# PEER expert dots: the last slot group of the second token block moves from TensorE transposes to VectorE, with semaphore counts rebased and the start of the add phase reordered

A Trainium2 kernel in raw Bass, reviewed for correctness before it was run.

## The reference

~~~python
import math
import jax, jax.numpy as jnp
from jax import lax
import numpy as np
D_MODEL = 2048
BATCH = 1
SEQ = 256
DEPTH = 2
CHUNK = 64
N_A = DEPTH // 2
N_B = DEPTH - N_A
CONV_WIDTH = 31
SB_HEADS = 16
SB_HEAD_DIM = D_MODEL // SB_HEADS
Q_BLOCK = 128
PEER_HEADS = 8
N_KEYS = 128
N_EXPERTS = N_KEYS * N_KEYS
PEER_TOPK = 16
D_QUERY = 256
D_QHALF = D_QUERY // 2
TOKEN_BLOCK = 128
ALPHA = (2.0 * DEPTH) ** 0.25
DEEPNORM_BETA = (8.0 * DEPTH) ** -0.25
LN_EPS = 1e-5
kernel_name = "yoco_conformer_stickbreaking_peer"
def layer_norm(x, g, b):
    xf = x.astype(jnp.float32)
    mu = jnp.mean(xf, axis=-1, keepdims=True)
    var = jnp.mean(jnp.square(xf - mu), axis=-1, keepdims=True)
    y = (xf - mu) * lax.rsqrt(var + LN_EPS)
    return (y * g + b).astype(x.dtype)
def conformer_conv(x, w_in, b_in, w_dw, b_dw, ln_g, ln_b, w_out, b_out):
    h = x @ w_in + b_in
    a, gate = jnp.split(h, 2, axis=-1)
    h = a * jax.nn.sigmoid(gate)
    h = lax.conv_general_dilated(
        h, w_dw.astype(h.dtype), window_strides=(1,), padding=[(CONV_WIDTH - 1, 0)],
        dimension_numbers=("NWC", "WIO", "NWC"), feature_group_count=D_MODEL) + b_dw
    h = layer_norm(h, ln_g, ln_b)
    h = jax.nn.swish(h)
    return h @ w_out + b_out
def split_heads(t):
    b, s, _ = t.shape
    return t.reshape(b, s, SB_HEADS, SB_HEAD_DIM).transpose(0, 2, 1, 3)
def stick_breaking_attention(q, k, v):
    seq = q.shape[2]
    scale = SB_HEAD_DIM ** -0.5
    outs = []
    for blk in range(seq // Q_BLOCK):
        t0, t1 = blk * Q_BLOCK, (blk + 1) * Q_BLOCK
        qb = q[:, :, t0:t1]
        kb = k[:, :, :t1]
        vb = v[:, :, :t1]
        z = jnp.einsum("bhtd,bhsd->bhts", qb, kb,
                       preferred_element_type=jnp.float32) * scale
        t_idx = t0 + jnp.arange(Q_BLOCK)[:, None]
        s_idx = jnp.arange(t1)[None, :]
        mask = s_idx < t_idx
        log_one_minus = jnp.where(mask, jax.nn.log_sigmoid(-z), 0.0)
        log_rest = lax.cumsum(log_one_minus, axis=3, reverse=True) - log_one_minus
        att = jnp.where(mask, jnp.exp(jax.nn.log_sigmoid(z) + log_rest), 0.0)
        outs.append(jnp.einsum("bhts,bhsd->bhtd", att.astype(vb.dtype), vb))
    return jnp.concatenate(outs, axis=2)
def peer(x, w_q, sub_keys, u_tab, v_tab):
    b, s, d = x.shape
    n_tok = b * s
    xt = x.reshape(n_tok, d)
    q = (xt @ w_q).reshape(n_tok, PEER_HEADS, 2, D_QHALF)
    sc = jnp.einsum("thcd,hckd->thck", q, sub_keys,
                    preferred_element_type=jnp.float32)
    top_s, top_i = lax.top_k(sc, PEER_TOPK)
    cand_s = (top_s[:, :, 0, :, None] + top_s[:, :, 1, None, :]).reshape(
        n_tok, PEER_HEADS, PEER_TOPK * PEER_TOPK)
    cand_e = (top_i[:, :, 0, :, None] * N_KEYS + top_i[:, :, 1, None, :]).reshape(
        n_tok, PEER_HEADS, PEER_TOPK * PEER_TOPK)
    best_s, best_j = lax.top_k(cand_s, PEER_TOPK)
    experts = jnp.take_along_axis(cand_e, best_j, axis=-1)
    gates = jax.nn.softmax(best_s, axis=-1).astype(x.dtype)
    n_blk = n_tok // TOKEN_BLOCK
    def block_fn(args):
        xb, eb, gb = args
        u = u_tab[eb]
        h = jnp.einsum("thkd,td->thk", u, xb)
        coef = gb * jax.nn.gelu(h, approximate=False)
        return jnp.einsum("thk,thkd->td", coef, v_tab[eb])
    out = lax.map(block_fn, (xt.reshape(n_blk, TOKEN_BLOCK, d),
                             experts.reshape(n_blk, TOKEN_BLOCK, PEER_HEADS, PEER_TOPK),
                             gates.reshape(n_blk, TOKEN_BLOCK, PEER_HEADS, PEER_TOPK)))
    return out.reshape(b, s, d)
def setup_inputs(seed: int = 0) -> dict:
    key = jax.random.key(seed)
    ks = jax.random.split(key, 20)
    D = D_MODEL
    f32 = jnp.float32
    nrm = lambda k, shape, scale: jax.random.normal(k, shape, f32) * scale
    return {
        "x": jax.random.normal(ks[0], (BATCH, SEQ, D), f32),
        "conv_w_in": nrm(ks[1], (N_A, D, 2 * D), D ** -0.5),
        "conv_b_in": nrm(ks[2], (N_A, 2 * D), 0.02),
        "conv_w_dw": nrm(ks[3], (N_A, CONV_WIDTH, 1, D), CONV_WIDTH ** -0.5),
        "conv_b_dw": nrm(ks[4], (N_A, D), 0.02),
        "conv_ln_g": 1.0 + nrm(ks[5], (N_A, D), 0.02),
        "conv_ln_b": nrm(ks[6], (N_A, D), 0.02),
        "conv_w_out": nrm(ks[7], (N_A, D, D), D ** -0.5 * DEEPNORM_BETA),
        "conv_b_out": nrm(ks[8], (N_A, D), 0.02),
        "attn_w_kv": jnp.concatenate([
            nrm(ks[9], (D, D), D ** -0.5),
            nrm(ks[10], (D, D), D ** -0.5 * DEEPNORM_BETA)], axis=1),
        "attn_w_q": nrm(ks[11], (N_B, D, D), D ** -0.5),
        "attn_w_o": nrm(ks[12], (N_B, D, D), D ** -0.5 * DEEPNORM_BETA),
        "peer_w_q": nrm(ks[13], (DEPTH, D, PEER_HEADS * D_QUERY), D ** -0.5),
        "peer_sub_keys": nrm(ks[14], (DEPTH, PEER_HEADS, 2, N_KEYS, D_QHALF), D_QHALF ** -0.5),
        "peer_u": nrm(ks[15], (DEPTH, N_EXPERTS, D), D ** -0.5),
        "peer_v": nrm(ks[16], (DEPTH, N_EXPERTS, D), DEEPNORM_BETA),
        "ln_g": 1.0 + nrm(ks[17], (DEPTH, 2, D), 0.02),
        "ln_b": nrm(ks[18], (DEPTH, 2, D), 0.02),
    }
def reference(x, conv_w_in, conv_b_in, conv_w_dw, conv_b_dw, conv_ln_g, conv_ln_b,
              conv_w_out, conv_b_out, attn_w_kv, attn_w_q, attn_w_o,
              peer_w_q, peer_sub_keys, peer_u, peer_v, ln_g, ln_b):
    k_shared = None
    v_shared = None
    for i in range(DEPTH):
        if i < N_A:
            y = conformer_conv(x, conv_w_in[i], conv_b_in[i], conv_w_dw[i], conv_b_dw[i],
                               conv_ln_g[i], conv_ln_b[i], conv_w_out[i], conv_b_out[i])
        else:
            j = i - N_A
            q = split_heads(x @ attn_w_q[j])
            o = stick_breaking_attention(q, k_shared, v_shared)
            b, _, s, _ = o.shape
            y = o.transpose(0, 2, 1, 3).reshape(b, s, D_MODEL) @ attn_w_o[j]
        x = layer_norm(ALPHA * x + y, ln_g[i, 0], ln_b[i, 0])
        x = layer_norm(ALPHA * x + peer(x, peer_w_q[i], peer_sub_keys[i], peer_u[i], peer_v[i]),
                       ln_g[i, 1], ln_b[i, 1])
        if i == N_A - 1:
            kv = x @ attn_w_kv
            k_part, v_part = jnp.split(kv, 2, axis=-1)
            k_shared = split_heads(k_part)
            v_shared = split_heads(v_part)
    return x
_drawn_inputs = setup_inputs
def setup_inputs(seed=0):
    import zlib
    import numpy as np
    out = dict(_drawn_inputs(seed))
    spreads = {}
    factors = {}
    for name, (base, spread) in spreads.items():
        noise = np.random.default_rng([zlib.crc32(name.encode()), seed]).standard_normal(out[name].shape)
        drawn = base * np.exp(spread * noise) if base else spread * noise
        out[name] = __import__('jax').numpy.asarray(drawn.astype(out[name].dtype))
    for name, factor in factors.items():
        out[name] = (out[name] * factor).astype(out[name].dtype)
    return out
~~~

## The kernel before

This version passed the check below.

Parts that the change does not touch are left out, as marked.

~~~python
from contextlib import ExitStack
import concourse.bass as bass
from concourse import mybir
F32 = mybir.dt.float32
F32R = mybir.dt.float32r
U32 = mybir.dt.uint32
F8 = mybir.dt.float8e4
ALU = mybir.AluOpType
ACT = mybir.ActivationFunctionType
AX_X = mybir.AxisListType.X
P = 128
LN_EPS = 1e-5
TOPK = 16
RING = 4
U_RING = 8
TURNED = (0, 4)
G_RING = 6
D_RING = 4
BATCH = 4
SETS = 4
PAIR = 2
FIRST_ADDS = 32
OPEN_GATHERS = 48
LAST = 6
DOUBLE = 2
OPEN_TILES = 2
LN_STEPS = 13
LN_HEAD = 9
HEAD_STEPS = 31
PART_LOGITS = 1
PART_INDEX = 15
PART_STEPS = 18
PILOT = 4
CH_DIVIDED = (7, 9, 11, 13)
EARLY_HEADS = 4
def build(nc, x, conv_w_in, conv_b_in, conv_w_dw, conv_b_dw, conv_ln_g, conv_ln_b, conv_w_out, conv_b_out,
          attn_w_kv, attn_w_q, attn_w_o, peer_w_q, peer_sub_keys, peer_u, peer_v, ln_g, ln_b, out):
    _, S, D = x.shape
    KC = D // P
    TB = S // P
    W = conv_w_dw.shape[1]
    PAD = W - 1
    HEADS = D // P
    LAYERS, PH, _, NKEY, DQ = peer_sub_keys.shape
    HC = PH * 2
    NEXP = peer_u.shape[1]
    SLOTS = PH * TOPK
    GROUPS = SLOTS // U_RING
    DOTTED = [s for s in range(U_RING) if s not in TURNED]
    NT, ND = len(TURNED), len(DOTTED)
    HALF = D // 2
    TILES = TB * SLOTS
    ADDS = TILES - LAST // TB
    BATCHES = P // BATCH
    ROUNDS = P // (SETS * PAIR)
    LOOP_ADDS = TILES // G_RING // 2 * 2 * G_RING
    V_COPIES = (LOOP_ADDS - OPEN_GATHERS) // G_RING
    ALPHA = (2.0 * LAYERS) ** 0.25
    SCALE = float(P) ** -0.5
    def head_at(h):
        return HEAD_STEPS * h + (PART_STEPS if h >= EARLY_HEADS else 0)
    def part_at(tb, half):
        n = 2 * tb + half
        return HEAD_STEPS * (PH if n else EARLY_HEADS) + PART_STEPS * n
    Q = D // 512
    PANELS = 8
    assert TB == 2 and KC == 16 and Q == 4 and NKEY == P and DQ == P and HC == KC
    P_OUT, P_WQ = 2 * PANELS, [3 * PANELS, 8 * PANELS]
    P_K, P_V, P_Q, P_O = 4 * PANELS, 5 * PANELS, 6 * PANELS, 7 * PANELS
    HALVES = 2 * PANELS
    CHUNK_STEPS = W + 2
    def first_half(n):
        return 2 * (n - P_OUT)
    IN_HALVES = 2 * P_OUT
    U_OUT, U_WQ = first_half(P_OUT), [first_half(n) for n in P_WQ]
    U_K, U_V, U_Q, U_O = first_half(P_K), first_half(P_V), first_half(P_Q), first_half(P_O)
    TOKEN_MAJOR = (range(U_OUT, U_OUT + HALVES), range(U_V, U_V + HALVES), range(U_O, U_O + HALVES))
    with ExitStack() as ctx:
        def sb(name, shape, dt=F32):
            return ctx.enter_context(nc.sbuf_tensor(name, shape, dt))
        def sem(name):
            return ctx.enter_context(nc.semaphore(name))
        ps = ctx.enter_context(nc.psum_tensor("ps", [P, 8, 512], F32))
# ... lines 84 to 98 left out
        NB_IN = 2 * KC
# ... lines 100 to 177 left out
        AW = S + P
# ... lines 179 to 255 left out
        def buffer_free(u):
            return max(IN_HALVES, IN_HALVES + u - 1)
        def u_tile(s):
            m = (s + U_RING - OPEN_TILES) % U_RING
            return ring[:, m // 2, (m % 2) * D:(m % 2 + 1) * D]
        def first_tile(s):
            return ln_rows[:, s, :] if s < OPEN_TILES else u_tile(s)
        def first_row(s):
            return open_row[s] if s < OPEN_TILES else u_row[s]
        def row_at(layer, tb, s):
            return ((layer * TB + tb) * GROUPS + 1 - (layer + 1 if s < OPEN_TILES else 0)) * 16
        def first_at(layer, s):
            return (layer + 1) * 16 if s < OPEN_TILES else row_at(layer, 0, s)
        def turned_banks(h):
            return ps[:, Q + 2 * h:Q + 2 * h + 2, :].rearrange("p a (b c) -> p (a b) c", c=P)
        def add_tile(k):
            if k < 4:
                return work[:, 16384 + k * HALF:16384 + (k + 1) * HALF]
# ... lines 274 to 285 left out
            return work[:, 2 * HALF + j * P:2 * HALF + (j + 1) * P]
        def dense_bank(tb, q):
            return Q * tb + q
        def coef_bank(tb):
            return (Q + 2) * tb
        def mix_bank(tb, b):
            return 2 * tb + b
        def adds_by(r):
            return 2 * (r + 1) + (r + 1) % 2
        def add_sum(tb):
            return ps[:, Q * tb:Q * tb + Q // 2, :].rearrange("p a b -> p (a b)")
        def tap_at(c):
            return (c + 2) * CHUNK_STEPS if c < KC // 2 else (KC // 2 + 2) * CHUNK_STEPS + (c - KC // 2) * (CHUNK_STEPS - 1)
        block = ctx.enter_context(nc.Block())
        @block.sync
        def _(sp):
            for tb in range(TB):
                sp.dma_start(x_tok[:, tb, :], x[0, tb * P:(tb + 1) * P, :]).then_inc(x_loaded, 16)
            def by_columns(w):
# ... lines 305 to 323 left out
            RT = W * KC // 4
# ... lines 325 to 329 left out
            with sp.Fori(1, 2 * PANELS // RING) as i:
                for s in range(RING):
                    sp.wait_ge(proj, 2 * RING * i + (2 * s - 2 * RING + (2 if s % 2 else 3)))
                    sp.dma_start(panel_chan(s), by_columns(w_in)[:, :, bass.ds(i * 512 + ((s % 2) * D + (s // 2) * 256), 256)]) \
                      .then_inc(panel[s], 16)
            def load_split(w, n, p, token_major=False, col=0):
                local = n - P_OUT
                if local < 2:
# ... lines 338 to 345 left out
            for p in range(PANELS):
                load_split(conv_w_out[0], P_OUT + p, p, True)
                if p == 1:
                    load_rows(0)
            for p in range(PANELS):
                load_split(peer_w_q[0], P_WQ[0] + p, p)
            def load_v(layer):
                rows = peer_v[layer]
                full = NKEY // D_RING - 1
                sp.wait_ge(u_used, (layer * TB * GROUPS + 1) * ND + 1)
                sp.wait_ge(u_turned, (layer * TB * GROUPS + 1) * 2 * NT + 2)
                for k in range(D_RING):
                    weighed = layer * ROUNDS * SETS // 2 + (k + 1) * (ROUNDS // D_RING) * SETS // 2
                    sp.wait_ge(set_weighed, weighed)
                    sp.wait_ge(set_weighed_pool, weighed)
                    sp.wait_ge(d_used, layer * NKEY + k + 1)
                    sp.dma_start(all_v[:, k, :], rows[k * P:(k + 1) * P, HALF:D]).then_inc(v_all[k], 16)
                with sp.Fori(1, full) as i:
                    for k in range(D_RING):
                        sp.wait_ge(d_used, i * D_RING + (layer * NKEY + k + 1))
# ... lines 366 to 374 left out
            load_v(0)
            sp.wait_ge(g_used, G_RING + ADDS - 1)
            for p in range(PANELS):
                load_split(attn_w_kv, P_K + p, p)
# ... lines 379 to 398 left out
        def _(pool):
            pool.memset(ones[:, :], 1.0).then_inc(consts, 1)
            pool.memset(mean_ones, 1.0 / D).then_inc(consts, 1)
            pool.memset(pilot_ones, 1.0 / (PILOT * P)).then_inc(consts, 1)
            pool.iota(iota_i, pattern=[[1, P]], base=0, channel_multiplier=0).then_inc(consts, 1)
            pool.wait_ge(consts, 4)
            pool.affine_select(ident[:, :], ones[:, :], pattern=[[-1, P]], base=0, channel_multiplier=1,
# ... lines 406 to 411 left out
            pool.wait_ge(consts, 8)
            pool.tensor_scalar(alpha_ident[:, :], ident[:, :], ALPHA, None, ALU.mult).then_inc(consts, 1)
            def split_half(u):
                pool.wait_ge(w_rounded, u + 1)
# ... lines 416 to 424 left out
            for layer in range(LAYERS):
                pool.wait_ge(w_split, U_WQ[layer])
                def copy_numbers(half, tb, slots, copies):
                    pool.tensor_copy(index_now[:, half, :], index[:, tb, slots]).then_inc(index_copied, 1)
                    pool.wait_ge(index_copied, copies)
                    pool.sem_inc(pool_tick, 1)
                def issue(tile, half, s, landed_in):
                    pool.indirect_dma_start(
                        tile, None, u_tab, bass.IndirectOffsetOnAxis(ap=index_now[:, half, s:s + 1], axis=0)).then_inc(landed_in, 16)
                def gather_tile(half, s, turns, uses):
                    if s in TURNED:
                        pool.wait_ge(u_turned, turns + (2 * TURNED.index(s) + 2))
                    else:
                        pool.wait_ge(u_used, uses + (DOTTED.index(s) + 1))
                    pool.sem_inc(pool_tick, 1)
                    issue(u_tile(s), half, s, u_row[s])
                def gather_group(tb, group, half, i=None, first=0):
                    n = (layer * TB + tb) * GROUPS + group
                    copies = layer * (TB * GROUPS + V_COPIES) + tb * GROUPS + group + 1
                    slot = group * U_RING
                    if i is None:
                        copy_numbers(half, tb, slice(slot, slot + U_RING), copies)
                    else:
                        copy_numbers(half, tb, bass.ds(i * (2 * U_RING) + slot, U_RING), i * 2 + copies)
                    for s in range(first):
                        issue(u_tile(s), half, s, u_row[s])
                    for s in range(first, U_RING):
                        gather_tile(half, s, n * (2 * NT) if i is None else i * (4 * NT) + n * (2 * NT),
                                    n * ND if i is None else i * (2 * ND) + n * ND)
                for u in range(HALVES):
                    split_half(U_WQ[layer] + u)
                    if u == HALVES - 3:
                        pool.wait_ge(route[layer], part_at(0, 0) + PART_INDEX)
                        copy_numbers(0, 0, slice(0, U_RING), layer * (TB * GROUPS + V_COPIES) + 1)
                        for s in range(2):
                            issue(first_tile(s), 0, s, first_row(s))
                    if u == HALVES - 2:
                        pool.wait_ge(w_split, U_WQ[layer] + HALVES - 2)
# ... lines 463 to 480 left out
                opened = OPEN_GATHERS // G_RING
                copied = layer * (TB * GROUPS + V_COPIES) + TB * GROUPS - opened
                def gather_add(n):
                    pool.wait_ge(g_used, layer * ADDS + n + 1)
                    pool.indirect_dma_start(
                        add_tile(n % G_RING), None, v_tab,
                        bass.IndirectOffsetOnAxis(ap=index_v[:, n % TB, n // TB:n // TB + 1], axis=0)).then_inc(g_row[n % G_RING], 16)
                for n in range(G_RING):
                    if n == 2:
                        pool.wait_ge(h_steps, 2 + 2 * NT * GROUPS * TB * (layer + 1))
                    gather_add(n)
                pool.wait_ge(slot_taken, layer * TB + 2)
                pool.wait_ge(stored_made, (layer + 1) * BATCHES)
                for r in range(ROUNDS):
                    for m in range(SETS // 2, SETS):
                        n = r * SETS + m
                        pool.wait_ge(set_used, layer * ROUNDS * SETS + n + 1)
                        pool.tensor_tensor(out=hot_set[:, m, 0, :, :], in0=hot_8[:, n * PAIR:(n + 1) * PAIR, :],
                                           in1=by_slot[:, 1, 2, n * PAIR:(n + 1) * PAIR].unsqueeze(2).to_broadcast([P, PAIR, P]),
# ... lines 500 to 504 left out
                def gather_adds(half, first_slot, count, copies, n):
# ... lines 506 to 508 left out
                    for k in range(TB * count):
                        pool.wait_ge(g_used, n + k)
                        pool.sem_inc(pool_tick, 1)
                        pool.indirect_dma_start(
                            add_tile(k), None, v_tab,
                            bass.IndirectOffsetOnAxis(ap=index_add[:, half, k % TB, k // TB:k // TB + 1], axis=0)).then_inc(g_row[k], 16)
                with pool.Fori(opened // 2, LOOP_ADDS // (2 * G_RING)) as i:
                    for half in range(2):
# ... lines 517 to 526 left out
        def _(pe):
# ... lines 528 to 542 left out
            def passes(k, u, hi, lo, cols, x_cols):
                for w, xx in ((w_hi, hi), (w_hi, lo), (w_lo, hi)):
                    yield half_as(w, u)[:, k, cols] if cols is not None else half_as(w, u), xx[:, k, x_cols]
            def multiply_chan(u, j, split_from=None):
                for k in range(KC):
                    if split_from is not None and k % 4 == 0:
# ... lines 549 to 552 left out
            def split_chan(u0, taken0, split_from):
                with pe.Fori(0, HALVES // 8) as i:
                    for j in range(8):
                        pe.wait_ge(w_split, i * 8 + (u0 + j + 1))
                        pe.wait_ge(chunk_taken, i * 8 + (taken0 + j + 1))
                        multiply_chan(u0 + j, j, None if j else split_from)
            def split_tok(u0, hi, lo, ready, add, bank_free=None, taken=()):
                def multiply(k, tb):
                    for q in range(Q):
# ... lines 562 to 614 left out
            RT = W * KC // 4
# ... lines 616 to 651 left out
            def peer(layer):
# ... lines 653 to 660 left out
                def head_scores(h):
                    if h == 0:
                        pe.wait_ge(sk_taken, 4 * (layer + 1))
                    for m in range(2 * h, 2 * h + 2):
# ... lines 665 to 668 left out
                        mm.then_inc(score_ready, 1)
                def query_product(m, k, w, xx, start=False, stop=False):
                    return pe.matmul(ps[:, m % 8, 0:S], half_as(w, U_WQ[layer] + m)[:, k, :], xx[:, k, :], start=start, stop=stop,
                                     skip_group_check=True)
# ... lines 673 to 709 left out
                def turn_numbers():
                    pe.wait_ge(route[layer], part_at(1, 1) + PART_INDEX)
                    for tb in range(TB):
                        for c in range(2):
                            mm = pe.transpose(ps[:, tb, c * P:(c + 1) * P], row_e[:, tb, c, :], ident[:, :])
                        mm.then_inc(numbers_ready, 1)
                def turn_coef(tb):
                    pe.wait_ge(numbers_taken, (layer + 1) * TB)
                    pe.wait_ge(coef_done, layer * TB + tb + 1)
                    pe.transpose(ps[:, coef_bank(tb), 0:P], coef[:, tb, :], ident[:, :]).then_inc(slot_ready, 1)
                def mix_pair(i, step, off):
                    for b in range(2):
                        n = 2 * off + b + 1
# ... lines 723 to 727 left out
                def mix_round(i):
                    for m in range(SETS):
                        at = layer * ROUNDS * SETS // 2 + m % 2 + 1
                        pe.wait_ge(set_weighed if m < SETS // 2 else set_weighed_pool, i * (SETS // 2) + at)
                        if m % 2 == 0:
                            pe.wait_ge(mix_taken, i * 2 + ((layer * TB + 1) * BATCHES + m // 2 + 1))
                            pe.wait_ge(set_made, i * 2 + (layer * ROUNDS * 2 + m // 2 + 1))
                        for k in range(PAIR):
                            at = (m % 2 * PAIR + k) * P
                            mm = pe.matmul(ps[:, mix_bank(1, m // 2), at:at + P], hot_set[:, m, 1, k, :], hot_set[:, m, 0, k, :], start=True, stop=True)
                        mm.then_inc(set_used, 1)
                def turn_dot_x(tb):
                    for h in range(2):
                        for c in range(KC // 2):
                            k = h * (KC // 2) + c
                            mm = pe.transpose(turned_banks(h)[:, c, :], x_tok[:, tb, k * P:(k + 1) * P], ident[:, :])
                        mm.then_inc(dot_x_turned, 1)
                    pe.wait_ge(dot_x_taken, 2 * (layer * TB + tb + 1))
                def turned_dots(tb, i, opening=False):
                    base = (layer * TB + tb) * GROUPS
                    for e, s in enumerate(TURNED):
                        n = base * NT + e
                        if opening:
                            pe.wait_ge(first_row(s), first_at(layer, s))
                        else:
                            pe.wait_ge(u_row[s], i * 16 + row_at(layer, tb, s))
                        for h in range(2):
                            pe.wait_ge(u_taken, i * (2 * NT) + (2 * n + h + 1))
                            for c in range(KC // 2):
                                k = h * (KC // 2) + c
                                mm = pe.transpose(turned_banks(h)[:, c, :], (first_tile if opening else u_tile)(s)[:, k * P:(k + 1) * P], ident[:, :])
                            mm.then_inc(u_turned, 1)
                        pe.wait_ge(h_taken, i * NT + (n + 1))
                        for h in range(2):
                            pe.wait_ge(u_taken, i * (2 * NT) + (2 * n + h + 3))
                            for c in range(KC // 2):
                                mm = pe.matmul(ps[:, 2 + e, 0:P], u_chan[:, h, c, :], x_dot[:, h * (KC // 2) + c, :],
                                               start=(h == 0 and c == 0), stop=(h == 1 and c == KC // 2 - 1), skip_group_check=True)
                            mm.then_inc(h_steps, 1)
                turn_dot_x(0)
                turned_dots(0, 0, True)
                with pe.Fori(1, GROUPS) as i:
                    turned_dots(0, i)
                turn_dot_x(1)
                turned_dots(1, 0)
                turn_numbers()
                turned_dots(1, 1)
                turn_coef(0)
                with pe.Fori(0, DOUBLE) as i:
                    for off in range(2):
                        mix_pair(i, 2, off)
                    turned_dots(1, i + 2)
                with pe.Fori(2 * DOUBLE, GROUPS) as i:
                    mix_pair(i, 1, 0)
                    turned_dots(1, i)
                pe.wait_ge(mix_taken, 2 + BATCHES * (TB * layer + 1))
                for q in range(Q // 2):
                    mm = residual(0, q)
                mm.then_inc(x_scaled, 1)
                turn_coef(1)
                for q in range(Q // 2):
                    mm = residual(1, q)
                mm.then_inc(x_scaled, 1)
                for i in range(ROUNDS):
                    if i % 2 == 0:
                        n = 2 * i
                        pe.wait_ge(open_diag, layer * ROUNDS // 2 + i // 2 + 1)
                        pe.wait_ge(g_row[n % G_RING], (layer * -(-(TILES - n % G_RING) // G_RING) + n // G_RING + 1) * 16)
                        pe.wait_ge(g_used, G_RING + layer * ADDS + n)
                        for q in range(Q // 2):
                            mm = pe.matmul(ps[:, q, :], open_weight[:, i // 2 % 2, :], add_tile(n % G_RING)[:, q * 512:(q + 1) * 512],
                                           start=False, stop=True, skip_group_check=True)
                        mm.then_inc(g_used, 1)
                    mix_round(i)
                pe.wait_ge(mix_taken, 2 + BATCHES * TB * (layer + 1))
                for tb in range(TB):
                    for q in range(Q // 2, Q):
                        residual(tb, q)
                def weigh(row, tile, tb):
                    for q in range(Q // 2, Q):
                        mm = pe.matmul(ps[:, dense_bank(tb, q), :], mix[tb][:, row, :], tile[:, q * 512 - HALF:(q + 1) * 512 - HALF],
                                       start=False, stop=True, skip_group_check=True)
# ... lines 810 to 820 left out
                for k in range(D_RING):
                    weigh(full * D_RING + k, last_row(k), 1).then_inc(d_used, 1)
                pe.wait_ge(g_used, G_RING + layer * ADDS + TILES - LAST)
                for j in range(LAST // TB):
                    n = TILES - LAST + TB * j + 1
                    pe.wait_ge(last_diag, layer * (LAST // TB) + j + 1)
                    pe.wait_ge(g_row[n % G_RING], ((layer + 1) * -(-(TILES - n % G_RING) // G_RING)) * 16)
                    for q in range(Q // 2):
                        mm = pe.matmul(ps[:, Q + q, :], last_weight(j), add_tile(n % G_RING)[:, q * 512:(q + 1) * 512],
# ... lines 830 to 833 left out
            split_chan(U_K, 16, 8 + Q)
            split_tok(U_V, x_hi, x_lo, lambda k: None, False, lambda b: pe.wait_ge(chunk_taken, 8 + 16 + 8 + b + 1))
            def open_o(k, bank):
                pe.wait_ge(w_split, U_O + k + 1)
# ... lines 838 to 902 left out
        def _(act):
# ... lines 904 to 990 left out
            def peer(layer):
# ... lines 992 to 1022 left out
                    if m == HALVES - 4:
                        exp_of(layer, 0, 0)
                take_scores(PH - 1)
                def take_numbers():
                    for tb in range(TB):
                        act.wait_ge(numbers_ready, layer * TB + tb + 1)
                        act.activation(by_slot[:, tb, 0:2, :], ps[:, tb, 0:2 * P].rearrange("p (a b) -> p a b", a=2), ACT.Copy) \
                           .then_inc(numbers_taken, 1)
                def gelu_of(tb):
                    n = layer * TB + tb
                    act.wait_ge(u_used, ND * (1 + (n + 1) * GROUPS))
                    act.wait_ge(h_taken, NT * (1 + (n + 1) * GROUPS))
                    act.activation(coef[:, tb, :], coef[:, tb, :], ACT.Gelu).then_inc(gelu_done, 1)
                def take_coef(tb):
                    act.wait_ge(slot_ready, layer * TB + tb + 1)
                    act.activation(by_slot[:, tb, 2, :], ps[:, coef_bank(tb), 0:P], ACT.Copy).then_inc(slot_taken, 1)
                def take_pair(i, step, off, b):
                    act.wait_ge(mix_ready, i * (2 * step) + (layer * BATCHES + 2 * off + b + 1))
                    act.activation(mix[0][:, :, bass.ds(i * (2 * BATCH * step) + (2 * off + b) * BATCH, BATCH)],
                                   ps[:, mix_bank(0, b), :].rearrange("p (k a) -> p a k", k=BATCH), ACT.Copy).then_inc(mix_taken, 1)
                def take_round(i, b):
                    act.wait_ge(set_used, i * SETS + (SETS + layer * ROUNDS * SETS + 2 * b + 2))
                    act.activation(mix[1][:, :, bass.ds(i * (2 * BATCH) + b * BATCH, BATCH)],
                                   ps[:, mix_bank(1, b), :].rearrange("p (k a) -> p a k", k=BATCH), ACT.Copy).then_inc(mix_taken, 1)
                def weigh_hot(i, step, off, b):
                    for k in range(BATCH):
                        last = act.activation(hot_1[:, b, k, :], hot_1[:, b, k, :], ACT.Copy,
                                              scale=by_slot[:, 0, 2, bass.ds(i * (2 * BATCH * step) + ((2 * off + b) * BATCH + k), 1)])
                    last.then_inc(hot_ready, 1)
                def take_dot_x(tb):
                    for h in range(2):
                        act.wait_ge(dot_x_turned, 2 * (layer * TB + tb) + h + 1)
                        act.activation(x_dot[:, h * (KC // 2):(h + 1) * (KC // 2), :], turned_banks(h), ACT.Copy).then_inc(dot_x_taken, 1)
                def take_turned(tb, i):
                    for e in range(NT):
                        n = (layer * TB + tb) * GROUPS * NT + e
                        for h in range(2):
                            act.wait_ge(u_turned, i * (2 * NT) + (2 * NT + 2 * n + h + 1))
                            act.sem_inc(act_tick, 1)
                            act.wait_ge(h_steps, i * (2 * NT) + (2 * n + h + 1))
                            act.sem_inc(act_tick, 1)
                            act.activation(u_chan[:, h, :, :], turned_banks(h), ACT.Copy).then_inc(u_taken, 1)
                take_dot_x(0)
                with act.Fori(0, 4) as i:
                    take_turned(0, i)
# ... lines 1068 to 1084 left out
                made = layer * 2 * BATCHES
                def weigh_pair(i, step, off):
                    for b in range(2):
                        act.wait_ge(hot_made, i * (4 * step) + (made + 4 * off + 2 * b + 2))
                        weigh_hot(i, step, off, b)
                        if b:
                            take_pair(i, step, off, 0)
                    take_pair(i, step, off, 1)
                with act.Fori(0, DOUBLE) as i:
                    for off in range(2):
                        weigh_pair(i, 2, off)
                    take_turned(1, i + 2)
                with act.Fori(2 * DOUBLE, GROUPS) as i:
                    weigh_pair(i, 1, 0)
                    take_turned(1, i)
                act.wait_ge(u_taken, 2 + (layer + 1) * 2 * NT * TB * GROUPS)
                act.activation(ps[:, 7, 0:P], iota_f[:, :], ACT.Copy).then_inc(iota_copied, 1)
                def open_diagonal(i):
                    if i >= 4:
                        act.wait_ge(g_used, G_RING + layer * ADDS + 2 * (i - 4) + 1)
                    elif layer:
                        act.wait_ge(g_used, G_RING + 2 * (ROUNDS - 4 + i) + 1)
                    act.activation(open_weight[:, i // 2 % 2, :], ident[:, :], ACT.Copy, scale=coef[:, 0, i:i + 1]).then_inc(open_diag, 1)
                act.wait_ge(coef_done, layer * TB + 1)
                for i in (0, 2):
                    open_diagonal(i)
# ... lines 1111 to 1114 left out
                def weigh_set(i, m):
                    act.wait_ge(set_used, i * SETS + (layer * ROUNDS * SETS + m + 1))
                    for k in range(PAIR):
                        token = i * (SETS * PAIR) + m * PAIR + k
# ... lines 1119 to 1189 left out
        def _(dve):
# ... lines 1191 to 1360 left out
            HH, HS = PH // 2, SLOTS // 2
            def part_numbers(layer, tb, half):
# ... lines 1363 to 1368 left out
                flat_j = best_j[:, tb, heads, :].rearrange("p h k -> p (h k)")
                dve.tensor_scalar(row_j[:, 0, slots], flat_j, 4, None, ALU.logical_shift_right).then_inc(done, 1)
                dve.tensor_scalar(row_j[:, 1, slots], flat_j, TOPK - 1, None, ALU.bitwise_and).then_inc(done, 1)
                dve.wait_ge(done, at + 3)
                dve.tensor_copy(row_f[:, 0, slots], row_j[:, 0, slots]).then_inc(done, 1)
# ... lines 1374 to 1392 left out
            def part_index(layer, tb, half):
# ... lines 1394 to 1398 left out
                dve.wait_ge(done, at + 13)
                dve.tensor_scalar(index[:, tb, slots], row_f[:, 0, slots], float(layer * NEXP), None, ALU.add).then_inc(done, 1)
                dve.tensor_scalar(index_v[:, tb, slots], row_f[:, 0, slots], 2.0, float(2 * layer * NEXP), ALU.mult, ALU.add).then_inc(done, 1)
                dve.wait_ge(route_exp, 2 * TB * layer + 2 * tb + half + 1)
# ... lines 1403 to 1416 left out
            def peer(layer):
# ... lines 1418 to 1424 left out
                def mixer_sum(tb, q):
                    if q == 0 and tb == 0:
                        dve.wait_ge(g_used, G_RING + (layer + 1) * ADDS)
                    elif q == 0:
                        dve.wait_ge(last_sum, layer + 1)
                norm(2 * layer, 0, lambda q: sublayer_sum(0, q))
                norm(2 * layer, 1, lambda q: sublayer_sum(1, q), lambda: x_low(1 + 2 * layer, 0))
                x_low(1 + 2 * layer, 1)
                def dot(tb, tile, landed_in, landed_at, slot):
                    dve.wait_ge(landed_in, landed_at)
                    dve.scalar_tensor_tensor(out=tile, in0=tile, scalar=1.0, in1=x_tok[:, tb, :],
                                             op0=ALU.mult, op1=ALU.mult, accum_out=coef[:, tb, slot]).then_inc(u_used, 1)
                def take_dot(tb, e, steps, slot):
                    dve.wait_ge(h_steps, steps)
                    block = ps[:, 2 + e, 0:P]
                    dve.scalar_tensor_tensor(out=block, in0=block, scalar=1.0, in1=ident[:, :],
                                             op0=ALU.mult, op1=ALU.mult, accum_out=coef[:, tb, slot]).then_inc(h_taken, 1)
                def dots(tb, first, last):
                    base = (layer * TB + tb) * GROUPS
                    with dve.Fori(first, last) as i:
                        for s in range(U_RING):
                            if s in TURNED:
                                e = TURNED.index(s)
                                take_dot(tb, e, i * (2 * NT) + (2 * ((base - 1) * NT + e) + 4), bass.ds(i * U_RING + s - U_RING, 1))
                            else:
                                dot(tb, u_tile(s), u_row[s], i * 16 + row_at(layer, tb, s), bass.ds(i * U_RING + s, 1))
                def last_dot(tb, e):
                    s = TURNED[e]
                    take_dot(tb, e, 2 * (((layer * TB + tb + 1) * GROUPS - 1) * NT + e) + 4, slice(SLOTS - U_RING + s, SLOTS - U_RING + s + 1))
                def opening_dots(tb, first, last):
                    for s in range(first, last):
                        if s not in TURNED:
                            if tb == 0:
                                dot(tb, first_tile(s), first_row(s), first_at(layer, s), slice(s, s + 1))
                            else:
                                dot(tb, u_tile(s), u_row[s], row_at(layer, tb, s), slice(s, s + 1))
                        elif tb:
                            last_dot(tb - 1, TURNED.index(s))
                def weights(tb):
                    dve.wait_ge(gelu_done, layer * TB + tb + 1)
                    dve.tensor_tensor(out=coef[:, tb, :], in0=coef[:, tb, :], in1=gate[:, tb, :], op=ALU.mult).then_inc(coef_done, 1)
                def add(landed_in, tile, tb, n, slot):
                    dve.wait_ge(landed_in, n[0])
                    dve.wait_ge(g_used, n[1])
                    dve.scalar_tensor_tensor(out=add_sum(tb), in0=tile, scalar=coef[:, tb, slot], in1=add_sum(tb),
                                             op0=ALU.mult, op1=ALU.add).then_inc(g_used, 1)
                def masks(b):
                    if layer or b:
                        dve.wait_ge(mix_ready, layer * BATCHES + b - 1)
                    if layer and b < 2:
                        dve.wait_ge(set_used, SETS + layer * ROUNDS * SETS)
                    for c, hot_c in enumerate((hot_1, hot_2)):
                        dve.tensor_tensor(out=hot_c[:, b % 2, :, :], in0=iota_f[:, :].unsqueeze(1).to_broadcast([P, BATCH, P]),
                                          in1=by_slot[:, 0, c, b * BATCH:(b + 1) * BATCH].unsqueeze(2).to_broadcast([P, BATCH, P]),
                                          op=ALU.is_equal).then_inc(hot_made, 1)
                def mask_round(r):
                    for m in range(0, SETS, 2):
                        n = r * SETS + m
                        t = n * PAIR
                        dve.wait_ge(set_used, layer * ROUNDS * SETS + n + 2)
                        dve.tensor_tensor(out=hot_set[:, m:m + 2, 1, :, :],
                                          in0=ps[:, 7, 0:P].unsqueeze(1).unsqueeze(1).to_broadcast([P, 2, PAIR, P]),
                                          in1=by_slot[:, 1, 1, t:t + 2 * PAIR].rearrange("p (a b) -> p a b", a=2).unsqueeze(3).to_broadcast([P, 2, PAIR, P]),
                                          op=ALU.is_equal).then_inc(set_made, 1)
                def stored_masks(first, last):
                    for b in range(first, min(last, BATCHES)):
                        dve.tensor_tensor(out=hot_8[:, b * BATCH:(b + 1) * BATCH, :], in0=iota_f[:, :].unsqueeze(1).to_broadcast([P, BATCH, P]),
                                          in1=by_slot[:, 1, 0, b * BATCH:(b + 1) * BATCH].unsqueeze(2).to_broadcast([P, BATCH, P]),
                                          op=ALU.is_equal, saturate=False).then_inc(stored_made, 1)
                for h in range(EARLY_HEADS):
                    route_keys(layer, h)
# ... lines 1496 to 1532 left out
                dots(1, 1, 2)
                dve.wait_ge(numbers_taken, layer * TB + 1)
                for p in range(BATCHES // 2):
                    masks(2 * p)
                    masks(2 * p + 1)
                    if p >= 2 * DOUBLE:
                        if p == 2 * DOUBLE:
                            dve.wait_ge(numbers_taken, (layer + 1) * TB)
                        stored_masks(3 * (p - 2 * DOUBLE), 3 * (p - 2 * DOUBLE) + 3)
                        dots(1, p, p + 1)
                    elif p % 2:
                        dots(1, 2 + p // 2, 3 + p // 2)
                dve.wait_ge(mix_ready, (layer + 1) * BATCHES)
                for e in range(NT):
                    last_dot(1, e)
                weights(1)
                dve.wait_ge(iota_copied, layer + 1)
                mask_round(0)
                uses = [-(-(TILES - k) // G_RING) for k in range(G_RING)]
                def ring_add(n):
                    k = n % G_RING
                    add(g_row[k], add_tile(k), n % TB, ((layer * uses[k] + n // G_RING + 1) * 16, G_RING + layer * ADDS + n - 1),
                        slice(n // TB, n // TB + 1))
                for n in range(ROUNDS):
                    if n:
                        mask_round(n)
                    if n == 0:
                        dve.wait_ge(x_scaled, (layer + 1) * TB)
                    for m in range(adds_by(n - 1), adds_by(n)):
                        if m % 4 == 1:
                            dve.wait_ge(g_used, G_RING + layer * ADDS + m)
                        if m % 4:
                            ring_add(m)
                turns = (TILES - FIRST_ADDS) // G_RING - 1
                with dve.Fori(0, turns) as i:
                    for m in range(G_RING):
                        n = FIRST_ADDS + m
                        k = n % G_RING
# ... lines 1571 to 1640 left out
_INS = ["x", "conv_w_in", "conv_b_in", "conv_w_dw", "conv_b_dw", "conv_ln_g", "conv_ln_b", "conv_w_out", "conv_b_out",
        "attn_w_kv", "attn_w_q", "attn_w_o", "peer_w_q", "peer_sub_keys", "peer_u", "peer_v", "ln_g", "ln_b"]
def kernel(**inputs):
# ... lines 1644 to 1648 left out
    for name in _INS:
        a = np.ascontiguousarray(inputs[name])
        arrays[f"in_{name}"] = a
        args.append(nc.dram_tensor(f"in_{name}", a.shape, mybir.dt.from_np(a.dtype), kind="ExternalInput").ap())
    out = nc.dram_tensor("out_dram", inputs["x"].shape, F32, kind="ExternalOutput").ap()
# ... lines 1654 to 1657 left out
~~~

## The change

In each layer the last of the 32 U-row groups no longer sends its two turned slots through TensorE and ScalarE. VectorE dots all eight tiles directly in `closing_dots`, so TensorE can leave the dot pipeline one group earlier. Per-layer counts become 31 turned groups and 194 VectorE dots, expressed by `turn_base` and `dot_base`. TensorE then runs the second residual and the first open add before `turn_coef(1)`, so that work overlaps the closing dots, the GELU and the gate product.

~~~diff
--- before.py
+++ after.py
@@ -49,8 +49,10 @@
     DOTTED = [s for s in range(U_RING) if s not in TURNED]
     NT, ND = len(TURNED), len(DOTTED)
     HALF = D // 2
     TILES = TB * SLOTS
+    TURN_GROUPS = TB * GROUPS - 1
+    DOTS = TB * GROUPS * ND + NT
     ADDS = TILES - LAST // TB
     BATCHES = P // BATCH
     ROUNDS = P // (SETS * PAIR)
     LOOP_ADDS = TILES // G_RING // 2 * 2 * G_RING
@@ -291,8 +293,12 @@
         def mix_bank(tb, b):
             return 2 * tb + b
         def adds_by(r):
             return 2 * (r + 1) + (r + 1) % 2
+        def turn_base(layer, tb):
+            return layer * TURN_GROUPS + tb * GROUPS
+        def dot_base(layer, tb):
+            return layer * DOTS + tb * GROUPS * ND
         def add_sum(tb):
             return ps[:, Q * tb:Q * tb + Q // 2, :].rearrange("p a b -> p (a b)")
         def tap_at(c):
             return (c + 2) * CHUNK_STEPS if c < KC // 2 else (KC // 2 + 2) * CHUNK_STEPS + (c - KC // 2) * (CHUNK_STEPS - 1)
@@ -351,10 +357,10 @@
                 load_split(peer_w_q[0], P_WQ[0] + p, p)
             def load_v(layer):
                 rows = peer_v[layer]
                 full = NKEY // D_RING - 1
-                sp.wait_ge(u_used, (layer * TB * GROUPS + 1) * ND + 1)
-                sp.wait_ge(u_turned, (layer * TB * GROUPS + 1) * 2 * NT + 2)
+                sp.wait_ge(u_used, ND + dot_base(layer, 0) + 1)
+                sp.wait_ge(u_turned, (1 + turn_base(layer, 0)) * 2 * NT + 2)
                 for k in range(D_RING):
                     weighed = layer * ROUNDS * SETS // 2 + (k + 1) * (ROUNDS // D_RING) * SETS // 2
                     sp.wait_ge(set_weighed, weighed)
                     sp.wait_ge(set_weighed_pool, weighed)
@@ -438,9 +444,10 @@
                         pool.wait_ge(u_used, uses + (DOTTED.index(s) + 1))
                     pool.sem_inc(pool_tick, 1)
                     issue(u_tile(s), half, s, u_row[s])
                 def gather_group(tb, group, half, i=None, first=0):
-                    n = (layer * TB + tb) * GROUPS + group
+                    turns = (turn_base(layer, tb) + group) * (2 * NT)
+                    uses = dot_base(layer, tb) + group * ND
                     copies = layer * (TB * GROUPS + V_COPIES) + tb * GROUPS + group + 1
                     slot = group * U_RING
                     if i is None:
                         copy_numbers(half, tb, slice(slot, slot + U_RING), copies)
@@ -448,10 +455,9 @@
                         copy_numbers(half, tb, bass.ds(i * (2 * U_RING) + slot, U_RING), i * 2 + copies)
                     for s in range(first):
                         issue(u_tile(s), half, s, u_row[s])
                     for s in range(first, U_RING):
-                        gather_tile(half, s, n * (2 * NT) if i is None else i * (4 * NT) + n * (2 * NT),
-                                    n * ND if i is None else i * (2 * ND) + n * ND)
+                        gather_tile(half, s, turns if i is None else i * (4 * NT) + turns, uses if i is None else i * (2 * ND) + uses)
                 for u in range(HALVES):
                     split_half(U_WQ[layer] + u)
                     if u == HALVES - 3:
                         pool.wait_ge(route[layer], part_at(0, 0) + PART_INDEX)
@@ -486,9 +492,9 @@
                         add_tile(n % G_RING), None, v_tab,
                         bass.IndirectOffsetOnAxis(ap=index_v[:, n % TB, n // TB:n // TB + 1], axis=0)).then_inc(g_row[n % G_RING], 16)
                 for n in range(G_RING):
                     if n == 2:
-                        pool.wait_ge(h_steps, 2 + 2 * NT * GROUPS * TB * (layer + 1))
+                        pool.wait_ge(h_steps, 2 + 2 * NT * turn_base(layer + 1, 0))
                     gather_add(n)
                 pool.wait_ge(slot_taken, layer * TB + 2)
                 pool.wait_ge(stored_made, (layer + 1) * BATCHES)
                 for r in range(ROUNDS):
@@ -743,9 +749,9 @@
                             mm = pe.transpose(turned_banks(h)[:, c, :], x_tok[:, tb, k * P:(k + 1) * P], ident[:, :])
                         mm.then_inc(dot_x_turned, 1)
                     pe.wait_ge(dot_x_taken, 2 * (layer * TB + tb + 1))
                 def turned_dots(tb, i, opening=False):
-                    base = (layer * TB + tb) * GROUPS
+                    base = turn_base(layer, tb)
                     for e, s in enumerate(TURNED):
                         n = base * NT + e
                         if opening:
                             pe.wait_ge(first_row(s), first_at(layer, s))
@@ -776,29 +782,34 @@
                 with pe.Fori(0, DOUBLE) as i:
                     for off in range(2):
                         mix_pair(i, 2, off)
                     turned_dots(1, i + 2)
-                with pe.Fori(2 * DOUBLE, GROUPS) as i:
+                with pe.Fori(2 * DOUBLE, GROUPS - 1) as i:
                     mix_pair(i, 1, 0)
                     turned_dots(1, i)
+                mix_pair(GROUPS - 1, 1, 0)
                 pe.wait_ge(mix_taken, 2 + BATCHES * (TB * layer + 1))
                 for q in range(Q // 2):
                     mm = residual(0, q)
                 mm.then_inc(x_scaled, 1)
-                turn_coef(1)
+                pe.wait_ge(u_taken, 2 + 2 * NT * turn_base(layer + 1, 0))
                 for q in range(Q // 2):
                     mm = residual(1, q)
                 mm.then_inc(x_scaled, 1)
+                def open_add(i):
+                    n = 2 * i
+                    pe.wait_ge(open_diag, layer * ROUNDS // 2 + i // 2 + 1)
+                    pe.wait_ge(g_row[n % G_RING], (layer * -(-(TILES - n % G_RING) // G_RING) + n // G_RING + 1) * 16)
+                    pe.wait_ge(g_used, G_RING + layer * ADDS + n)
+                    for q in range(Q // 2):
+                        mm = pe.matmul(ps[:, q, :], open_weight[:, i // 2 % 2, :], add_tile(n % G_RING)[:, q * 512:(q + 1) * 512],
+                                       start=False, stop=True, skip_group_check=True)
+                    mm.then_inc(g_used, 1)
+                open_add(0)
+                turn_coef(1)
                 for i in range(ROUNDS):
-                    if i % 2 == 0:
-                        n = 2 * i
-                        pe.wait_ge(open_diag, layer * ROUNDS // 2 + i // 2 + 1)
-                        pe.wait_ge(g_row[n % G_RING], (layer * -(-(TILES - n % G_RING) // G_RING) + n // G_RING + 1) * 16)
-                        pe.wait_ge(g_used, G_RING + layer * ADDS + n)
-                        for q in range(Q // 2):
-                            mm = pe.matmul(ps[:, q, :], open_weight[:, i // 2 % 2, :], add_tile(n % G_RING)[:, q * 512:(q + 1) * 512],
-                                           start=False, stop=True, skip_group_check=True)
-                        mm.then_inc(g_used, 1)
+                    if i and i % 2 == 0:
+                        open_add(i)
                     mix_round(i)
                 pe.wait_ge(mix_taken, 2 + BATCHES * TB * (layer + 1))
                 for tb in range(TB):
                     for q in range(Q // 2, Q):
@@ -1028,11 +1039,10 @@
                         act.wait_ge(numbers_ready, layer * TB + tb + 1)
                         act.activation(by_slot[:, tb, 0:2, :], ps[:, tb, 0:2 * P].rearrange("p (a b) -> p a b", a=2), ACT.Copy) \
                            .then_inc(numbers_taken, 1)
                 def gelu_of(tb):
-                    n = layer * TB + tb
-                    act.wait_ge(u_used, ND * (1 + (n + 1) * GROUPS))
-                    act.wait_ge(h_taken, NT * (1 + (n + 1) * GROUPS))
+                    act.wait_ge(u_used, ND + (dot_base(layer + 1, 0) if tb else dot_base(layer, 1)))
+                    act.wait_ge(h_taken, NT * (1 + (turn_base(layer + 1, 0) if tb else turn_base(layer, 1))))
                     act.activation(coef[:, tb, :], coef[:, tb, :], ACT.Gelu).then_inc(gelu_done, 1)
                 def take_coef(tb):
                     act.wait_ge(slot_ready, layer * TB + tb + 1)
                     act.activation(by_slot[:, tb, 2, :], ps[:, coef_bank(tb), 0:P], ACT.Copy).then_inc(slot_taken, 1)
@@ -1054,9 +1064,9 @@
                         act.wait_ge(dot_x_turned, 2 * (layer * TB + tb) + h + 1)
                         act.activation(x_dot[:, h * (KC // 2):(h + 1) * (KC // 2), :], turned_banks(h), ACT.Copy).then_inc(dot_x_taken, 1)
                 def take_turned(tb, i):
                     for e in range(NT):
-                        n = (layer * TB + tb) * GROUPS * NT + e
+                        n = turn_base(layer, tb) * NT + e
                         for h in range(2):
                             act.wait_ge(u_turned, i * (2 * NT) + (2 * NT + 2 * n + h + 1))
                             act.sem_inc(act_tick, 1)
                             act.wait_ge(h_steps, i * (2 * NT) + (2 * n + h + 1))
@@ -1093,12 +1103,13 @@
                 with act.Fori(0, DOUBLE) as i:
                     for off in range(2):
                         weigh_pair(i, 2, off)
                     take_turned(1, i + 2)
-                with act.Fori(2 * DOUBLE, GROUPS) as i:
+                with act.Fori(2 * DOUBLE, GROUPS - 1) as i:
                     weigh_pair(i, 1, 0)
                     take_turned(1, i)
-                act.wait_ge(u_taken, 2 + (layer + 1) * 2 * NT * TB * GROUPS)
+                weigh_pair(GROUPS - 1, 1, 0)
+                act.wait_ge(u_taken, 2 + 2 * NT * turn_base(layer + 1, 0))
                 act.activation(ps[:, 7, 0:P], iota_f[:, :], ACT.Copy).then_inc(iota_copied, 1)
                 def open_diagonal(i):
                     if i >= 4:
                         act.wait_ge(g_used, G_RING + layer * ADDS + 2 * (i - 4) + 1)
@@ -1439,9 +1450,9 @@
                     block = ps[:, 2 + e, 0:P]
                     dve.scalar_tensor_tensor(out=block, in0=block, scalar=1.0, in1=ident[:, :],
                                              op0=ALU.mult, op1=ALU.mult, accum_out=coef[:, tb, slot]).then_inc(h_taken, 1)
                 def dots(tb, first, last):
-                    base = (layer * TB + tb) * GROUPS
+                    base = turn_base(layer, tb)
                     with dve.Fori(first, last) as i:
                         for s in range(U_RING):
                             if s in TURNED:
                                 e = TURNED.index(s)
@@ -1449,9 +1460,16 @@
                             else:
                                 dot(tb, u_tile(s), u_row[s], i * 16 + row_at(layer, tb, s), bass.ds(i * U_RING + s, 1))
                 def last_dot(tb, e):
                     s = TURNED[e]
-                    take_dot(tb, e, 2 * (((layer * TB + tb + 1) * GROUPS - 1) * NT + e) + 4, slice(SLOTS - U_RING + s, SLOTS - U_RING + s + 1))
+                    take_dot(tb, e, 2 * ((turn_base(layer, tb + 1) - 1) * NT + e) + 4, slice(SLOTS - U_RING + s, SLOTS - U_RING + s + 1))
+                def closing_dots():
+                    i = GROUPS - 1
+                    for s in range(U_RING):
+                        if s in TURNED:
+                            e = TURNED.index(s)
+                            take_dot(1, e, 2 * ((turn_base(layer, 1) + i - 1) * NT + e) + 4, slice((i - 1) * U_RING + s, (i - 1) * U_RING + s + 1))
+                        dot(1, u_tile(s), u_row[s], i * 16 + row_at(layer, 1, s), slice(i * U_RING + s, i * U_RING + s + 1))
                 def opening_dots(tb, first, last):
                     for s in range(first, last):
                         if s not in TURNED:
                             if tb == 0:
@@ -1538,14 +1556,15 @@
                     if p >= 2 * DOUBLE:
                         if p == 2 * DOUBLE:
                             dve.wait_ge(numbers_taken, (layer + 1) * TB)
                         stored_masks(3 * (p - 2 * DOUBLE), 3 * (p - 2 * DOUBLE) + 3)
-                        dots(1, p, p + 1)
+                        if p < GROUPS - 1:
+                            dots(1, p, p + 1)
+                        else:
+                            closing_dots()
                     elif p % 2:
                         dots(1, 2 + p // 2, 3 + p // 2)
                 dve.wait_ge(mix_ready, (layer + 1) * BATCHES)
-                for e in range(NT):
-                    last_dot(1, e)
                 weights(1)
                 dve.wait_ge(iota_copied, layer + 1)
                 mask_round(0)
                 uses = [-(-(TILES - k) // G_RING) for k in range(G_RING)]
@@ -1557,8 +1576,9 @@
                     if n:
                         mask_round(n)
                     if n == 0:
                         dve.wait_ge(x_scaled, (layer + 1) * TB)
+                        dve.wait_ge(coef_done, (layer + 1) * TB)
                     for m in range(adds_by(n - 1), adds_by(n)):
                         if m % 4 == 1:
                             dve.wait_ge(g_used, G_RING + layer * ADDS + m)
                         if m % 4:
~~~

## The check

The check is the build for the chip, then a run in the instruction-level simulator with its race detector on. The run must end, and the outputs must be finite and agree with the reference within bounds. The ways it can end:

A. it passes
B. a data race: two accesses to the same memory (SBUF, PSUM or DRAM) that nothing orders, a PSUM bank conflict among them
C. a semaphore race: a wait that different increments can meet, or an increment or clear that is not ordered with a wait and can change what the wait sees
D. deadlock or hang: instructions wait on each other for ever, whether the build finds the cycle, the simulator stops, or the run times out
E. NaN or inf turns up in an output or on the way
F. wrong values: finite, but they differ from the reference by more than the check allows
G. a read of memory that was never written or still holds another tile's data, or an access out of bounds
H. the build refuses the kernel: no space, an operand or instruction that the hardware rules do not allow, or a check of the builder such as low-precision accumulation
I. the chip stops the program with an error

## The review, before the run

Constants: GROUPS=16, NT=2, ND=6, TURN_GROUPS=31, DOTS=194, ADDS=253. The existing formulas imply initial values u_used=6, u_turned=4, u_taken=2, h_steps=2 and h_taken=2.

**Counts per layer**
- `u_turned`, `u_taken` and `h_steps` gain 31·4=124, `h_taken` gains 62, and `u_used` gains 31·6+8=194.
- `gelu_of(1)` waits for u_used 6+194(L+1) and h_taken 2+62(L+1). Both are exactly the totals.
- `gelu_of(0)` in layer 1 waits for 6+194+96=296, which is 200+96.
- `load_v(1)` waits for u_used 201 and u_turned 130. Layer 0 ends at 200 and 128, so these still name the first dotted and first turned opening tile.
- The pool's `h_steps` wait is 2+124(L+1), the total. The old 2+128(L+1) would have hung.
- `u_row` counts do not change, because every row is still gathered. `closing_dots` uses the `row_at` landing value TensorE would have used.

**closing_dots**
- At i=15 its `take_dot` threshold equals the one in `dots`. It writes slots 112 and 116 for group 14, then 120 and 124 as direct dots. No slot is missed or written twice, and dropping `last_dot(1, e)` is right.

**Ring reuse**
- Within a layer, group n waits only on group n−1, and only the last group has a different mix.
- Across layers, the `u_turned` wait no longer covers closing tiles 0 and 4. Panel loads go into part of the ring in between, behind `sp.wait_ge(g_used, G_RING + ADDS - 1)`, which follows VectorE's closing dots.
- If `mix[1]` shares the ring, its ScalarE writes still follow `gelu_of(1)` and the `mix_round` after `turn_coef(1)`.

**Loop peel and progress**
- TensorE and ScalarE both stop their loops at the bound 15 and then run pair 15 with a plain integer.
- VectorE makes masks 30 and 31 before `closing_dots`, so `mix_pair(15)` is fed.
- Group 14 `h_steps` come from `turned_dots(1,14)`, which needs the gathered `u_row` tiles, `take_turned(1,14)` and group 13 `h_taken`. There is no cycle.
- `open_add(0)` needs `open_diag` (tb=0 coefficients) and `g_row[0]`, which the pool issues before it waits on `slot_taken`. There is no cycle there either.

**Reordered tail**
- Residual(1) writes banks 4 and 5, and the new `u_taken` wait covers ScalarE's last read of them.
- Meanwhile VectorE uses banks 2 and 3, ScalarE writes bank 7, and `turn_coef(1)` uses bank 6. `open_add(0)` uses banks 0 and 1 after the `mix_taken` wait. No bank is shared.
- `x_scaled` used to imply `coef_done` for tb=1, which protected VectorE's own write-then-scalar-read of `coef`. The Trainium skill's VectorE page says program order alone does not make this safe. The added `dve.wait_ge(coef_done, (layer + 1) * TB)` restores it.
- Banks 2 and 3 are next written by `mix_round(0)`, after `set_made` and `coef_done`, so after the last `take_dot`.

**Least trusted place**
- The pool's wait at `n == 2` used to imply that `mix_pair(15)` had finished. Now it does not, so add tiles 2 to 5 may land while `hot_1` and `hot_2` are still read.
- `masks` waits on `set_used` before rewriting them in layer 1, which indicates they share space with `hot_set`. `hot_set` is live together with the add tiles, so those two cannot overlap.
- The `hot_set` writers are safe. VectorE waits for full `mix_ready`, ScalarE has passed `take_pair`, and the pool waits on `slot_taken` after `turn_coef(1)`.
- The `h_steps` wait suggests `u_chan` or `x_dot` as the alias, and both are finished by then.
- The remaining doubt is an unshown line with an old count, or `bass.ds` with an integer. The integer round loop, with `coef[:, 0, i:i+1]` in `open_diagonal`, suggests `take_round` already passes integers.

**Numerics**
- Two slots per layer change from a matmul to an fp32 VectorE dot, which is harmless.

Chances: A 0.81, B 0.07, C 0.02, D 0.05, E 0.01, F 0.02, G 0.01, H 0.01, I 0.00.
Forecast: A

## The result

The version passed the check. It also gave the right result on a Trainium2 chip.

## An earlier try

An earlier version of this change failed with a data race:

~~~text
RaceCondition: Single-core race (core 0)
READ(coef) without proper synchronization with prior op WRITE(coef) which is DVE instruction #1304, but this READ is only synchronized with DVE instructions through #1303.
Prior Instruction I-16514 : DVE TensorTensor wait:S[gelu_done]>=2 out=[dt.float32@coef_set+128:[[256, 128], [1, 128]]] in=[dt.float32@coef_set+128:[[256, 128], [1, 128]], dt.float32@gate_set+128:[[256, 128], [1, 128]]] op=AluOpType.mult  update:S[coef_done]++1
Current Instruction I-16524 : DVE TensorScalarPtr wait:S[g_used]>=6 out=[dt.float32@ps_set+2048:[[4096, 128], [1, 1024]]] in=[dt.float32@work_set+17408:[[20480, 128], [1, 1024]], dt.float32@coef_set+128:[[256, 128], [1, 1]], dt.float32@ps_set+2048:[[4096, 128], [1, 1024]]] op0=AluOpType.mult reverse0=False op1=AluOpType.add reverse1=False apply_transpose=False is_tensor_scalar_addr=False is_scalar_tensor_tensor=True is_tensor_tensor_scan=False negate_second_output=False  update:S[g_used]++1
~~~

From that version to this one:

~~~diff
--- before.py
+++ after.py
@@ -1571,18 +1571,19 @@
                 def ring_add(n):
                     k = n % G_RING
                     add(g_row[k], add_tile(k), n % TB, ((layer * uses[k] + n // G_RING + 1) * 16, G_RING + layer * ADDS + n - 1),
                         slice(n // TB, n // TB + 1))
                 for n in range(ROUNDS):
                     if n:
                         mask_round(n)
                     if n == 0:
                         dve.wait_ge(x_scaled, (layer + 1) * TB)
+                        dve.wait_ge(coef_done, (layer + 1) * TB)
                     for m in range(adds_by(n - 1), adds_by(n)):
                         if m % 4 == 1:
                             dve.wait_ge(g_used, G_RING + layer * ADDS + m)
                         if m % 4:
                             ring_add(m)
                 turns = (TILES - FIRST_ADDS) // G_RING - 1
                 with dve.Fori(0, turns) as i:
                     for m in range(G_RING):
                         n = FIRST_ADDS + m
~~~

## Which parts matter

Each of these was run through the same check:

- the change without its part at lines 442 to 490 (from `n = (layer * TB + tb) * GROUPS + group`) of the kernel before: deadlocked ("DeadlockException: Deadlock detected! / simulate(): machine quiescent with 17 timeline(s) still parked — deadlock: /   core 0 I-1206: parked on SemWait { wait: SyncWait { sync_type: semaphore, id: 182, ant_name: Some("h_steps"), wait_mode: sem_ge_imm, wait_value: Some(130), wait_reg: None }, receive_overhead_ns: 8 }")
- the change without its part at lines 791 to 1058 (from `for i in range(ROUNDS):`) of the kernel before: deadlocked ("DeadlockException: Deadlock detected! / simulate(): machine quiescent with 8 timeline(s) still parked — deadlock: /   core 0 I-12232: parked on SemWait { wait: SyncWait { sync_type: semaphore, id: 183, ant_name: Some("h_taken"), wait_mode: sem_ge_imm, wait_value: Some(66), wait_reg: None }, receive_overhead_ns: 8 }")

## Why

**The write and read of `coef` on VectorE.** `weights(1)` writes `coef[:, 1, :]`. `ring_add(1)` then reads `coef[:, 1, 0:1]` as its scalar on the same engine.

In the kernel before, `turn_coef(1)` waited for `coef_done` ahead of TensorE's second `x_scaled` increment. VectorE's wait on `x_scaled` therefore also covered the write. The change puts residual(1) and `open_add(0)` ahead of `turn_coef(1)`, so neither `x_scaled` nor the `g_used` increment of `open_add(0)` carries that order any more.

The earlier try decides this place. It lacked `dve.wait_ge(coef_done, (layer + 1) * TB)` and was refused with "READ(coef) without proper synchronization with prior op WRITE(coef)". The writer waits for gelu_done>=2, which is `weights(1)` in layer 0. The reader waits for g_used>=6 and takes work_set+17408, which is `add_tile(1)`, so it is `ring_add(1)`. The added wait follows `weights(1)` in VectorE's code, so it cannot block itself.

**The totals of turned work.** One layer turns 31 groups, so `h_steps` gains 31·4 = 124 and `h_taken` gains 62. The wait formulas imply a start of 2 for each, since the lines that set them are left out. Layer 0 therefore ends at 126 and 64.

- With the pool part left out, the run stopped at `h_steps` ≥ 130, which is 2 + 2·2·16·2. The pool waits there before `gather_add(2)`. TensorE would raise `h_steps` again only in layer 1, behind `open_add(2)`. That call needs `g_row[4]`, and the pool gathers for it after the blocked wait.
- With the part at lines 791 to 1058 left out, it stopped at `h_taken` ≥ 66, which is 2·(1+32), the old wait in `gelu_of(1)` of layer 0. VectorE's next `h_taken` increments are in layer 1, behind `weights(1)`, which waits for `gelu_done` ≥ 2. ScalarE thus waits for VectorE, and VectorE waits for ScalarE.

**Counts that are too low.** The old `u_used` wait in `gelu_of(1)` was 198, while layer 0 now ends at 200. With only `h_taken` corrected, GELU could start before the dots of slots 126 and 127 were done (not run).

In layer 1 the old pool count for the dotted tiles is two lower than `dot_base(layer, tb) + group * ND`. A ring tile could then be gathered again two dots too early (not run). The `h_steps` wait stopped that run in layer 0, so it shows nothing about this value.

**Coverage of the last group.** `closing_dots` takes group 14's turned sums into slots 112 and 116. It also dots all eight tiles of group 15. No slot is missed or written twice, so dropping `last_dot(1, e)` is right. `mix_pair(GROUPS - 1, 1, 0)` and `weigh_pair(GROUPS - 1, 1, 0)` keep the pair that the shortened loops no longer issue.

**PSUM in the reordered tail.** Residual(1) writes banks 4 and 5, which ScalarE last reads in `take_turned(1, 14)`. The line `pe.wait_ge(u_taken, 2 + 2 * NT * turn_base(layer + 1, 0))` asks for 126 in layer 0. TensorE has already waited for that value before its last product: trip 14, e = 1, h = 1 gives 56 + 66 + 4 = 126. VectorE's closing sums are in banks 2 and 3, the open add in 0 and 1, the turned coefficients in 6 and the iota copy in 7.

**Not settled.** No run removes the `u_taken` wait, `closing_dots` or the `load_v` counts alone. The layout of the shared SBUF buffers is in lines left out. That add tiles 2 to 5 do not overlay masks `mix_pair(15)` still reads rests on the passing run.

## On a chip

This version also gave the right result on a Trainium2 chip, so the pass is not the only evidence, though that result shows nothing about timing margins. Whether the earlier try would have gone wrong on a chip is open (not run): the Trainium skill's VectorE page reports stale scalar operands when two VectorE ops follow each other without a semaphore, but says one intervening op removes the effect, and by the code `mask_round(0)` sits between the write and the read.

## The review in hindsight

The forecast was right. The deciding step was in the reordered tail: "`x_scaled` used to imply `coef_done` for tb=1", followed by the finding that the added wait restores it. The earlier try failed at exactly that place for want of exactly that line. The remark that "The old 2+128(L+1) would have hung" is also borne out by the run that parked at 130.

There are two small points to add. The review says "the new `u_taken` wait covers ScalarE's last read" of banks 4 and 5. That is true, but TensorE had already waited for the same value inside `turned_dots(1, 14)`, so that line adds no new order.

It also did not work out what the old counts would do in `gelu_of(1)`. There `h_taken` would wait for 66 against a total of 64, and `u_used` for 198 against 200. One is too high and hangs, the other is too low and, with `h_taken` corrected, could let GELU start early (not run).

The place it trusted least, the overlap of add tiles with the masks, was argued from neighbouring waits because the layout is not printed. The pass does not contradict it.

## What to carry to other kernels

When an instruction that waits on a semaphore is moved later, list every consumer that reached that wait only through a later increment of the same engine, and make sure that each one is still ordered, as the one added wait does here for VectorE's reads of `coef`. This includes a write and a read on one engine: the race detector refused the earlier try for a VectorE write followed by a VectorE scalar read. When work leaves a counted pipeline, recompute every wait on its per-layer total, because a count left too high can park an engine for ever, as in both runs with a part left out, and a count left too low can let a consumer start early (not run).
